# Two-layer transformer trunk with adaptive normalisation and sixteen-expert routed feed-forward

A Trainium2 kernel in raw Bass, and a series of changes to it. Each change is traced through the code, then its result is given.

The kernel runs two layers over 512 tokens: layer 0 mixes by attention and convolution, layer 1 by pooling, and each layer ends in a routed feed-forward of 16 experts. For the routing, DVE builds one-hot matrices from slot positions, PE multiplies them into small token and gate tables in PSUM, and DVE turns these into token indices and per-slot gates. Pool gathers each expert's rows from `xhat_dram` and scatter-adds the results into `h_dram`, while SP streams expert weights through four slots, three in `ring` and one in `xu`. PE, ACT and DVE walk the experts with `loop_experts`, which issues bodies either with a Python integer `e` or inside `Fori` with a loop value. Explicit semaphores order the engines against one another, and many of the counts carry an offset of `HEAD` or of the layer.

## The inputs

The reference program's inputs, by name, type and shape:

~~~text
x: float32 [1, 512, 1024]
c: float32 [1, 1024]
w_ada: float32 [2, 1024, 6144]
b_ada: float32 [2, 6144]
norm_mix: float32 [2, 1024]
norm_ffn: float32 [2, 1024]
w_in: float32 [1, 1024, 2304]
w_out: float32 [1, 1024, 1024]
sinks: float32 [1, 8]
conv_w: float32 [1, 3, 512]
w_pool: float32 [1, 4, 256, 256]
pool_scale: float32 [1, 1024]
w_router: float32 [1024, 16]
b_router: float32 [16]
w_gate: float32 [2, 16, 1024, 256]
w_up: float32 [2, 16, 1024, 256]
w_down: float32 [2, 16, 256, 1024]
norm_final: float32 [1024]
~~~

## The kernel

This version passes the check below. Parts that the changes do not touch are left out, as marked.

~~~python
from contextlib import ExitStack
import concourse.bass as bass
from concourse import mybir
F32 = mybir.dt.float32
BF16 = mybir.dt.bfloat16
I32 = mybir.dt.int32
U32 = mybir.dt.uint32
ALU = mybir.AluOpType
ACT = mybir.ActivationFunctionType
AX = mybir.AxisListType
P = 128
SEQ, D = 512, 1024
T = SEQ // P
KD = D // P
LAYERS = 2
EPS = 1e-6
MODW = 6 * D
PIECES = [(l, a) for l in range(LAYERS) for a in range(6) if l or a > 1]
NPC = len(PIECES)
ABUF = 5
PAIRS = KD // 2
HD, HEADS, KVH = 64, 8, 2
GH = HEADS // KVH
AW = HEADS * HD
K0, V0, B0, C0, X0 = AW, AW + 128, AW + 256, AW + 256 + 512, AW + 256 + 1024
CC = 4
E, EG, EPG, FF = 16, 4, 4, 256
NSLOT = 4
FAR = 4096.0
HEAD_AT = [[kv * GH + 2 * (g % 2) + g // 2 for g in range(GH)] for kv in range(KVH)]
ATT_U = T * KVH
HOT = [(0, 1), (1, 4), (4, 8), (8, 12), (12, 16)]
TABLE = [(0,), (1, 2, 3), (4, 5, 6, 7), (8, 12, 9, 13, 10, 14, 11, 15)]
TABLES = len(TABLE)
PLACE_OF = {e: at for at, e in enumerate(sum(TABLE, ()))}
TC, TOKC = 5, 2
HEAD = 1
ROUNDS = SEQ // P - 1
C_ID, C_BEF, C_DIST, C_SLOT, C_ONE, C_TOK, C_JLT, C_FST, C_PICK, C_END = (
    0, 128, 256, 512, 640, 768, 776, 792, 796, 797)
POOL_MAX = 16
M_IN, M_FIRST, M_WIDE, M_END = 0, P + POOL_MAX, P + POOL_MAX, 2 * (P + POOL_MAX)
def trunk(nc, x, c, w_ada, b_ada, norm_mix, norm_ffn, w_in, w_out, sinks, conv_w, w_pool, pool_scale,
          w_router, b_router, w_gate, w_up, w_down, norm_final, consts, pool_mats, out, mod_dram, xhat_dram, h_dram):
    ctx = ExitStack()
    with ctx:
        ctx.enter_context(nc.allow_non_contiguous_dma(reason="vectors of 1024 channels, 128k + p at partition p"))
        def sb(name, shape, dt=F32):
            return ctx.enter_context(nc.sbuf_tensor(name, shape, dt))
        def sem(name):
            return ctx.enter_context(nc.semaphore(name))
        h = sb("h", [P, T, D])
        xu = sb("xu", [P, 2 * T * D])
        xhat = xu[:, 0:T * D].rearrange("p (t d) -> p t d", t=T)
        uT = xu[:, T * D:2 * T * D].rearrange("p (k s) -> p k s", k=KD)
        cuT = xu[:, 0:CC * SEQ].rearrange("p (c s) -> p c s", c=CC)
        SLOT = 3 * KD * FF
        ring = sb("ring", [P, 3 * SLOT])
        WQKV, WC = KD * B0, KD * 512
        win_qkv = ring[:, 0:WQKV].rearrange("p (k n) -> p k n", k=KD)
        win_c, win_x, win_b = (ring[:, WQKV + i * WC:WQKV + (i + 1) * WC].rearrange("p (k n) -> p k n", k=KD)
                               for i in range(3))
        wo = ring[:, 0:KD * D].rearrange("p (c n) -> p c n", c=KD)
        WO_EARLY = WQKV // D
        def wslot(j):
            return ring[:, j * SLOT:(j + 1) * SLOT] if j < 3 else xu[:, 0:SLOT]
        def w_gu(j):
            return wslot(j)[:, 0:2 * KD * FF].rearrange("p (a k f) -> p a k f", a=2, k=KD)
        def w_dn(j):
            return wslot(j)[:, 2 * KD * FF:SLOT].rearrange("p (a d) -> p a d", a=2)
        adaw = sb("adaw", [P, ABUF, D])
        aflat = adaw[:, :, :].rearrange("p b n -> p (b n)")
        wpool = aflat[:, 0:KD * 256].rearrange("p (a n) -> p a n", a=KD)
        pmat = aflat[:, KD * 256:KD * 256 + 4 * M_END].rearrange("p (g n) -> p g n", g=4)
        acc = sb("acc", [P, 2, D])
        brow = sb("brow", [P, D])
        mrow = sb("mrow", [P, 2, 512])
        gbc = sb("gbc", [P, D])
# ... lines 79 to 81 left out
        WORK = 42 * 256
        work = sb("work", [P, WORK])
        at = [0]
        def take(n):
            at[0] += n
            assert at[0] <= WORK, at[0]
            return work[:, at[0] - n:at[0]]
        convT = take(CC * SEQ).rearrange("p (c s) -> p c s", c=CC)
        attnT = take(4 * SEQ).rearrange("p (c s) -> p c s", c=4)
# ... lines 91 to 97 left out
        PAIR = KD * 512
# ... lines 99 to 105 left out
        at[0] -= 2 * D
        sil = take(2 * FF).rearrange("p (b f) -> p b f", b=2)
        hid = take(2 * FF).rearrange("p (b f) -> p b f", b=2)
        hT = take(2 * P).rearrange("p (a s) -> p a s", a=2)
        tok_i = take(E).bitcast(U32)
# ... lines 111 to 121 left out
        def hot(e):
            return onehot[:, e // EPG % 2, :, e % EPG, :]
        small = xgT.rearrange("p b k s -> p (b k s)")
        pooled = uT
# ... lines 126 to 128 left out
        junk = work[:, 10 * D:10 * D + D // 2].bitcast(BF16)
        mixt = xu[:, 2 * D:4 * D].rearrange("p (b d) -> p b d", b=2)
        sel_tile = sb("sel_tile", [P, T * E], BF16)[:, :]
        cstb = sb("cstb", [P, 2 * P], BF16)
# ... lines 133 to 149 left out
        psA = ctx.enter_context(nc.psum_tensor("psA", [P, 1024], F32))
        ps2 = ctx.enter_context(nc.psum_tensor("ps2", [P, 512], F32))
        ps3 = ctx.enter_context(nc.psum_tensor("ps3", [P, 512], F32))
        ps4 = ctx.enter_context(nc.psum_tensor("ps4", [P, 512], F32))
        ps5 = ctx.enter_context(nc.psum_tensor("ps5", [P, 512], F32))
        psY = ctx.enter_context(nc.psum_tensor("psY", [P, 1024], F32))
# ... lines 156 to 206 left out
        onehot_ready, gates_ready = sem("onehot_ready"), sem("gates_ready")
        table_banked, table_ready = sem("table_banked"), sem("table_ready")
        flag_ready = sem("flag_ready")
        xg_clear = sem("xg_clear")
        xg_in = [sem(f"xg_in{j}") for j in range(4)]
        xT_banked, xT_act, xT_dve = sem("xT_banked"), sem("xT_act"), sem("xT_dve")
        gu_done, sil_ready, hid_ready = sem("gu_done"), sem("sil_ready"), sem("hid_ready")
# ... lines 214 to 237 left out
        N_SMALL = 5
        V_MIX, V_CONV, V_ROWS = 2 * KD, 4 * KD, 4 * KD + 3 * CC
        PROJ = [("q", i) for i in range(4)] + [("k", 0), ("v", 0)] + [(n, i) for i in range(CC) for n in "cxb"]
        ACT_SIDE = {"q", "k", "v", "c"}
        act_before = [sum(n in ACT_SIDE for n, _ in PROJ[:m]) for m in range(len(PROJ) + 1)]
        BESIDE = [([7], [8]), ([9], [10]), ([11], [12]), ([13], [14]), ([15], [16]), ([17], [])] + [([], [])] * 3
        LAG = 2
        PLACES = [5, 15] + [3, 3, 2] * 6 + [3, 2, 2, 2, 2, 1] + [0] * 3
        assert sum(PLACES) == NPC * KD
        def place_macs(i):
            at = sum(PLACES[:i])
            return range(at, at + PLACES[i])
        def place_totals(i):
            def summed(i):
                if i < 2:
                    return max(i, 0)
                return NPC if i == len(PLACES) - 1 else max(1, sum(PLACES[:i - LAG + 1]) // KD)
            return range(summed(i - 1), summed(i))
        def unit_places(u, q, what):
            return what(2 + 3 * u + q)
        LOADS = {0: ("c", C0), KD: ("x", X0), KD + 4: ("b", B0)}
        WO_AT = [5 * KD, 8 * KD]
        def mod_waits(eng, n):
            for q in (n, n - 1):
                eng.wait_ge(mod_stored[q % 2], 16 * (q // 2 + 1))
        def loop_experts(eng, body, first=0):
            for e in range(4 * first):
                body(e, e % 4, e // 4)
            with eng.Fori(first, E // 4 - 1) as i:
                for j in range(4):
                    body(4 * i + j, j, i)
            for j in range(4):
                body(E - 4 + j, j, E // 4 - 1)
        def turned_ps(e):
            return psY if isinstance(e, int) and e == 1 else psA
        block = ctx.enter_context(nc.Block())
        def overflow_sync(sp, l):
# ... lines 275 to 277 left out
            with sp.If(most > P):
                with sp.Fori(0, ROUNDS) as r:
                    with sp.Fori(0, E) as e:
                        n = r * E + e
                        gate = w_gate[l, bass.ds(e, 1)].rearrange("a (p k) f -> p (a k f)", k=KD)
                        up = w_up[l, bass.ds(e, 1)].rearrange("a (p k) f -> p (a k f)", k=KD)
                        down = w_down[l, bass.ds(e, 1)].rearrange("a (p c) d -> p (a c d)", c=2)
                        for s in (gate, up, down):
                            sp.lower_ap_dma(s)
                        sp.wait_ge(ov_dn[l], HEAD + n)
                        sp.dma_start(wslot(3)[:, 0:KD * FF], gate).then_inc(ov_w[l], 16)
                        sp.dma_start(wslot(3)[:, KD * FF:2 * KD * FF], up).then_inc(ov_w[l], 16)
                        sp.dma_start(wslot(3)[:, 2 * KD * FF:SLOT], down).then_inc(ov_w[l], 16)
                        sp.wait_ge(ov_out[l], 16 * n + 16)
                        sp.sem_inc(ov_through[l], 1)
                sp.wait_ge(ov_out[l], 16 * ROUNDS * E)
        @block.sync
        def _(sp):
            def load_ada(n):
                (l, a), k = PIECES[n // KD], n % KD
                if k == 0:
                    if n:
                        sp.wait_ge(mac_step, n - KD + 1)
                    else:
                        sp.wait_ge(brow_clear, 1)
                    sp.dma_start(brow[0:1, :], b_ada[l:l + 1, a * D:(a + 1) * D]).then_inc(bias_in, 16)
                if n >= ABUF:
                    sp.wait_ge(mac_step, n - ABUF + 1)
                elif n == 0:
                    sp.wait_ge(first_read, 3)
                sp.dma_start(adaw[:, n % ABUF, :], w_ada[l, :, a * D:(a + 1) * D].rearrange("(p k) n -> p k n", k=KD)
                             [:, k]).then_inc(ada_in[n % ABUF], 16)
            def load_expert(l, e, j, which=None):
                which = e if which is None else which
                gate = w_gate[l, bass.ds(which, 1)].rearrange("a (p k) f -> p (a k f)", k=KD)
                up = w_up[l, bass.ds(which, 1)].rearrange("a (p k) f -> p (a k f)", k=KD)
                down = w_down[l, bass.ds(which, 1)].rearrange("a (p c) d -> p (a c d)", c=2)
                if not isinstance(which, int):
                    for s in (gate, up, down):
                        sp.lower_ap_dma(s)
                if isinstance(e, int) and l * E + e < NSLOT:
                    pass
                else:
                    sp.wait_ge(dn_done, HEAD + l * E + e - 3)
                flat = wslot(j)
                sp.dma_start(flat[:, 0:KD * FF], gate).then_inc(gu_in[j], 16)
                sp.dma_start(flat[:, KD * FF:2 * KD * FF], up).then_inc(gu_in[j], 16)
                sp.dma_start(flat[:, 2 * KD * FF:SLOT], down).then_inc(dn_in[j], 16)
            for q in ov_through:
                sp.sem_inc(q, HEAD)
            for t in range(T):
                sp.dma_start(h[:, t, :], x[0, t * P:(t + 1) * P, :]).then_inc(x_in[t], 16)
            wsrc = w_in[0].rearrange("(k p) n -> p k n", p=P)
            for q in range(PAIRS):
                if q == 3:
                    sp.wait_ge(first_read, 1)
                src = w_ada[0].rearrange("(p j) (a n) -> p j a n", j=KD, n=D)[:, :, 0:2, q * 2 * P:(q + 1) * 2 * P]
                for half in range(2):
                    for a in range(2):
                        sp.dma_start(first_w[q][:, 4 * half:4 * half + 4, a], src[:, 4 * half:4 * half + 4, a]
# ... lines 338 to 341 left out
                if n in LOADS:
                    name, at0 = LOADS[n]
                    dst = {"c": win_c, "x": win_x, "b": win_b}[name]
                    sp.dma_start(dst, wsrc[:, :, at0:at0 + 512]).then_inc(win_in[name], 16)
                if n == WO_AT[0]:
                    sp.wait_ge(proj_ready, 6)
                    sp.dma_start(wo[:, 0:WO_EARLY], wo_src[:, 0:WO_EARLY]).then_inc(wout_in, 16)
                if n == WO_AT[1]:
                    sp.wait_ge(proj_ready, 16)
                    sp.dma_start(wo[:, WO_EARLY:], wo_src[:, WO_EARLY:]).then_inc(wout_in, 16)
                load_ada(n)
            sp.wait_ge(proj_ready, len(PROJ))
            load_expert(0, 2, 2)
            sp.wait_ge(mac_step, NPC * KD)
            sp.dma_start(wpool, w_pool[0].rearrange("g (c p) n -> p (g c) n", p=P)).then_inc(wpool_in, 16)
            sp.dma_start(pmat, pool_mats).then_inc(wpool_in, 16)
            sp.dma_start(psc, pool_scale.partition_broadcast(P).rearrange("p a d -> p (a d)")).then_inc(wpool_in, 16)
            for l in range(LAYERS):
                for t in range(T):
                    sp.wait_ge(xhat_ready, (2 * l + 1) * T + t + 1)
                    sp.dma_start(h_dram[l][t * P:(t + 1) * P, :], h[:, t, :]).then_inc(h_stored, 16)
                    sp.dma_start(xhat_dram[l][t * P:(t + 1) * P, :], xhat[:, t, :]).then_inc(xhat_stored, 16)
                if l == 0:
                    sp.wait_ge(mix_banked, T)
                    for e in range(2):
                        load_expert(0, e, e)
                if l == 0:
                    sp.wait_ge(xg_in[3], 16)
                sp.wait_ge(xhat_stored, 16 * T * (l + 1))
                sp.wait_ge(logits_ready, T * (l + 1))
                load_expert(l, 3, 3)
                for j in range(4):
                    load_expert(l, 4 + j, j)
                with sp.Fori(2, E // 4) as i:
                    for j in range(4):
                        load_expert(l, 4 * i + j, j, 2 * i + 4 + j // 2 + 4 * (j % 2))
                overflow_sync(sp, l)
                for j in range(2):
                    sp.wait_ge(y_out[j], 8 * E * (l + 1))
                for t in range(T):
                    sp.dma_start(h[:, t, :], h_dram[l][t * P:(t + 1) * P, :]).then_inc(h_back[t], 16)
                if l == 0:
                    for e in range(3):
                        load_expert(1, e, e)
            for t in range(T):
                sp.wait_ge(out_ready, t + 1)
# ... lines 388 to 390 left out
        def _(pool):
# ... lines 392 to 399 left out
            def load_gate(l, half):
                off = (3 * half + 2) * D
                mod_waits(pool, PIECES.index((l, 3 * half + 2)))
                pool.dma_start(gbc[:, :] if half else gmix[l], mod_dram[l:l + 1, off:off + D].partition_broadcast(P)
                               .rearrange("p a d -> p (a d)")).then_inc(gbc_in, 16)
# ... lines 405 to 414 left out
            for l in range(LAYERS):
# ... lines 416 to 431 left out
                def scatter(e):
# ... lines 433 to 439 left out
                    pool.indirect_dma_start(
                        out=h_dram[l], out_offset=bass.IndirectOffsetOnAxis(tok_i[:, e:e + 1], 0),
                        in_=yrow[:, e % 2, :], in_offset=None, bounds_check=SEQ - 1, oob_is_err=False,
                        compute_op=ALU.add).then_inc(y_out[e % 2], 16)
                for e in range(E):
                    for i in range(TABLES):
                        if e == PLACE_OF[TABLE[i][0]]:
                            pool.wait_ge(table_ready, l * TABLES + i + 1)
                    if e >= 4:
                        pool.wait_ge(xT_banked, l * E + e - 3)
                    pool.indirect_dma_start(
                        out=xg[:, e % 4, :], out_offset=None, in_=xhat_dram[l],
                        in_offset=bass.IndirectOffsetOnAxis(tok_i[:, e:e + 1], 0),
                        bounds_check=SEQ - 1, oob_is_err=False).then_inc(xg_in[e % 4], 16)
                    if e >= 3:
                        scatter(e - 3)
# ... lines 456 to 462 left out
                with pool.If(most > P):
                    with pool.Fori(0, ROUNDS * E) as n:
                        pool.wait_ge(ov_idx[l], n + 1)
                        pool.reg_add(bound, zero, SEQ - 1)
                        pool.indirect_dma_start(
                            out=xg[:, 0, :], out_offset=None, in_=xhat_dram[l],
                            in_offset=bass.IndirectOffsetOnAxis(ovtok[:, 0:1], 0),
                            bounds_check=bound, oob_is_err=False).then_inc(ov_xg[l], 16)
# ... lines 471 to 477 left out
        def _(act):
            alink = [0]
            def link(ins):
                alink[0] += 1
                ins.then_inc(link_act, 1)
                act.wait_ge(link_act, alink[0])
# ... lines 484 to 502 left out
            def root_ahead():
                act.activation(idle[:, 0:1], eps[:, 0:1], ACT.Sqrt)
# ... lines 505 to 517 left out
            def raw_half(t):
                act.wait_ge(uT_banked, 2 * t + 1)
                act.activation(uT[:, 0:KD // 2, t * P:(t + 1) * P],
                               first_ps[2 * t % 6].rearrange("p (k s) -> p k s", k=KD // 2), ACT.Copy
                               ).then_inc(uT_act, 1)
            def first_rows(q):
                act.wait_ge(first_read, q + 1)
                if q >= 2:
                    act.wait_ge(first_col, q - 1)
                act.activation(mrow[:, q % 2, :], ps5[:, :], ACT.Copy).then_inc(first_row, 1)
# ... lines 528 to 577 left out
            def share(u):
                act.wait_ge(rden_ready, u + 1)
                lo = 0 if u // KVH else P
                for g in range(GH):
                    ins = act.activation(prob[:, u % 2, g, lo:], prob[:, u % 2, g, lo:], ACT.Copy,
                                         scale=sm[:, u % 2, 4, g:g + 1])
                ins.then_inc(prob_ready, 1)
# ... lines 585 to 592 left out
            def empty_att(b):
                act.wait_ge(att_banked, KVH * (b + 1))
                act.activation(attnT[:, :, b * P:(b + 1) * P], ps4[:, :].rearrange("p (c s) -> p c s", c=4),
                               ACT.Copy).then_inc(att_ready, 1)
# ... lines 597 to 619 left out
            def expert_loop(l):
                def xT_half(e, j, i):
                    act.wait_ge(xT_banked, l * E + e + 1)
                    for k in range(KD // 2):
                        ins = act.activation(xgT[:, j % 2, k, :], turned_ps(e)[:, k * P:(k + 1) * P], ACT.Identity,
                                             scale=scl[:, 2 * l + 1, k:k + 1], bias=modc[:, 2 * l + 1, 0, k:k + 1])
                    ins.then_inc(xT_act, 1)
                def silu(e, j, i):
                    act.wait_ge(gu_done, l * E + e + 1)
                    act.activation(sil[:, j % 2, :], gu_ps[j % 2][:, 0:FF], ACT.Silu).then_inc(sil_ready, 1)
                def body(e, j, i):
                    static = isinstance(e, int)
                    if not static or e + 1 < E:
# ... lines 633 to 647 left out
                with act.If(most > P):
                    with act.Fori(0, ROUNDS * E) as n:
# ... lines 650 to 655 left out
                        act.wait_ge(ov_gu[l], n + 1)
                        act.activation(sil[:, 0, :], ps3[:, 0:FF], ACT.Silu).then_inc(ov_sil[l], 1)
                        act.wait_ge(ov_hb[l], n + 1)
                        act.activation(hT.rearrange("p a s -> p (a s)"), ps2[:, 0:2 * P], ACT.Copy
# ... lines 660 to 690 left out
        def _(dve):
            dlink = [0]
            def link(ins):
                dlink[0] += 1
                ins.then_inc(link_dve, 1)
                dve.wait_ge(link_dve, dlink[0])
# ... lines 697 to 708 left out
            def norm(s, t):
                dve.wait_ge(std_done, s * T + t + 1)
                link(dve.reciprocal(rstd[:, t:t + 1], rstd[:, t:t + 1]))
                dve.tensor_scalar(xhat[:, t, :], h[:, t, :], rstd[:, t:t + 1], None, ALU.mult
                                  ).then_inc(xhat_ready, 1)
            def scales(s):
                dve.wait_ge(modc_in[s], 16 if s == 2 else 32)
                dve.scalar_tensor_tensor(scl[:, s, :], modc[:, s, 1, :], 1.0, normc[:, s, :], ALU.add, ALU.mult
                                         ).then_inc(scl_ready, 1)
                dve.wait_ge(scl_ready, PAIRS + s)
            def raw_half(t):
                dve.wait_ge(uT_banked, 2 * t + 2)
                dve.tensor_copy(uT[:, KD // 2:KD, t * P:(t + 1) * P],
                                first_ps[(2 * t + 1) % 6].rearrange("p (k s) -> p k s", k=KD // 2)
                                ).then_inc(uT_dve, 1)
            def first_bias():
                dve.wait_ge(vcol_banked, 1)
                dve.tensor_copy(modc[:, 0, :, :], ps4[:, 32:32 + 2 * KD].rearrange("p (a k) -> p a k", a=2))
                dve.tensor_copy(cvw[:, :, :], ps4[:, 32 + V_CONV:32 + V_ROWS].rearrange("p (j c) -> p j c", j=3))
                link(dve.tensor_copy(normc[:, 0:3:2, :],
                                     ps4[:, 32 + V_MIX:32 + V_CONV].rearrange("p (l k) -> p l k", l=2)))
# ... lines 730 to 743 left out
            def spread(s, t):
                dve.wait_ge(tile_banked, 2 * (s // 2 * T + t) + 2)
                for q in range(KD // 2):
                    k = KD // 2 + q
                    ins = dve.tensor_scalar(uT[:, k, t * P:(t + 1) * P], tile_ps[1][:, q * P:(q + 1) * P],
                                            scl[:, s, k:k + 1], modc[:, s, 0, k:k + 1], ALU.mult, ALU.add)
                ins.then_inc(uT_dve, 1)
            def mix_in(t):
                dve.wait_ge(mix_banked, t + 1)
                link(dve.tensor_tensor(mixt[:, t % 2, :], mix_ps[t][:, :], gmix[0], ALU.mult))
                dve.tensor_tensor(h[:, t, :], h[:, t, :], mixt[:, t % 2, :], ALU.add
                                  ).then_inc(h_ready, 1)
            def spread_pool(half):
                for q in (1, 3):
                    k = half * KD // 2 + q
                    dve.wait_ge(pool_banked, k + 1)
                    dve.tensor_scalar(pooled[:, k, :], pool_ps[half][q], scl[:, 2, k:k + 1], None, ALU.mult
                                      ).then_inc(pooled_dve, 1)
            def pool_in(half, t):
                dve.wait_ge(mix_banked, T + half * T + t + 1)
                part = h[:, t, half * 512:(half + 1) * 512]
                ins = dve.tensor_tensor(part, part, pool_ps[half][t], ALU.add)
                if half:
                    ins.then_inc(h_ready, 1)
# ... lines 768 to 829 left out
            def divide(u):
                pb = u % 2
                dve.wait_ge(exp_done, u + 1)
                link(dve.tensor_tensor(sm[:, pb, 2, :], sm[:, pb, 2, :], sm[:, pb, 3, :], ALU.add))
                dve.reciprocal(sm[:, pb, 4, :], sm[:, pb, 2, :]).then_inc(rden_ready, 1)
# ... lines 835 to 862 left out
            def tiny(n, at0):
                return small[:, at0:at0 + n]
# ... lines 865 to 878 left out
            def route(l):
# ... lines 880 to 919 left out
                link(dve.scalar_tensor_tensor(posm, pos3, 1.0, sel3, ALU.add, ALU.mult))
                link(dve.tensor_scalar(posm, posm, -1.0, None, ALU.add))
                one_hots(l, 0)
                tokens(l, 0)
                one_hots(l, 1)
                tokens(l, 1)
                dve.tensor_reduce(maxn[:, l:l + 1], ps2[:, T * E:T * E + E], AX.X, ALU.max)
                link(dve.tensor_tensor(ws, sig_tile, sel, ALU.mult))
# ... lines 928 to 930 left out
                link(dve.reciprocal(wsum, wsum))
                gt3 = gate.rearrange("p (t e) -> p t e", t=T)
                rs3 = rest.rearrange("p (t e) -> p t e", t=T)
                link(dve.tensor_tensor(gt3, ws3, wsum.unsqueeze(2).broadcast_to([P, T, E]), ALU.mult))
# ... lines 935 to 938 left out
                dve.tensor_copy(rtab[:, :, :, 4], rs3).then_inc(gates_ready, 1)
            def one_hots(l, i):
                e0, e1 = HOT[i]
                dve.tensor_tensor(
                    onehot[:, e0 // EPG % 2, :, e0 % EPG:e0 % EPG + e1 - e0],
                    cst[:, C_SLOT:C_SLOT + P].unsqueeze(1).unsqueeze(1).broadcast_to([P, T, e1 - e0, P]),
                    posm[:, :, e0:e1].unsqueeze(3).broadcast_to([P, T, e1 - e0, P]),
                    ALU.is_equal).then_inc(onehot_ready, 1)
            def tokens(l, i):
                n = len(TABLE[i])
                at0 = PLACE_OF[TABLE[i][0]]
                t3 = tab[:, 0:n * TOKC].rearrange("p (e c) -> p e c", c=TOKC)
                dve.wait_ge(table_banked, l * TABLES + i + 1)
                link(dve.tensor_copy(tab[:, 0:n * TOKC], table_ps[i][:, at0 * TOKC:(at0 + n) * TOKC]))
                dve.scalar_tensor_tensor(tok_i[:, at0:at0 + n], t3[:, :, 0], FAR, t3[:, :, 1], ALU.add, ALU.add
                                         ).then_inc(table_ready, 1)
                dve.wait_ge(table_ready, l * TABLES + i + 1)
            def gates(l, half):
                n = E // 2
                cols = slice(half * n, half * n + n)
                t3 = tab[:, 0:n * 3].rearrange("p (e c) -> p e c", c=3)
                dve.wait_ge(table_banked, l * TABLES + half + 3)
                link(dve.tensor_copy(tab[:, 0:n * 3], ps5[:, 64 + half * 3 * n:64 + (half + 1) * 3 * n]))
                link(dve.tensor_tensor(gslot[:, cols], t3[:, :, 0], t3[:, :, 1], ALU.add))
                link(dve.tensor_tensor(gslot[:, cols], gslot[:, cols], t3[:, :, 2], ALU.add))
            def expert_loop(l):
                def xT_half(e, j, i):
                    dve.wait_ge(xT_banked, l * E + e + 1)
                    for k in range(KD // 2, KD):
                        ins = dve.tensor_scalar(xgT[:, j % 2, k, :], turned_ps(e)[:, k * P:(k + 1) * P],
                                                scl[:, 2 * l + 1, k:k + 1], modc[:, 2 * l + 1, 0, k:k + 1],
                                                ALU.mult, ALU.add)
                    ins.then_inc(xT_dve, 1)
                def times_up(e, j, i):
                    dve.wait_ge(sil_ready, l * E + e + 1)
                    dve.tensor_tensor(hid[:, j % 2, :], sil[:, j % 2, :], gu_ps[j % 2][:, FF:2 * FF], ALU.mult
                                      ).then_inc(hid_ready, 1)
                def body(e, j, i):
                    static = isinstance(e, int)
                    if not static or e + 1 < E:
                        dve.wait_ge(hT_banked, HEAD + l * E + e)
                        times_up(e + 1, j + 1, i)
                    if static and e == 0:
                        gates(l, 1)
                        tokens(l, 3)
                    if not static or e + 2 < E:
                        dve.wait_ge(gu_done, l * E + e + 1)
                        xT_half(e + 2, j, i)
                    dve.wait_ge(dn_done, HEAD + l * E + e + 1)
                    if not static or l * E + e >= 2:
                        dve.wait_ge(y_out[j % 2], 16 * (l * (E // 2) + 2 * i + j // 2))
                    for a in range(2):
                        ins = dve.scalar_tensor_tensor(yrow[:, j % 2, a * 512:(a + 1) * 512],
                                                       psY[:, a * 512:(a + 1) * 512], gslot[:, bass.ds(e, 1)],
                                                       gbc[:, a * 512:(a + 1) * 512], ALU.mult, ALU.mult)
                    ins.then_inc(y_ready, 1)
                xT_half(0, 0, 0)
                xT_half(1, 1, 0)
                one_hots(l, 2)
                gates(l, 0)
                tokens(l, 2)
                times_up(0, 0, 0)
                one_hots(l, 3)
                one_hots(l, 4)
                dve.wait_ge(gbc_in, 16 * (2 * l + 2))
                loop_experts(dve, body, first=1)
                dve.wait_ge(flag_ready, l + 1)
                most = dve.value_load(flag[0:1, l:l + 1], min_val=0, max_val=SEQ)
                with dve.If(most > P):
                    dve.wait_ge(y_out[1], 8 * E * (l + 1))
                    with dve.Fori(0, ROUNDS) as r:
                        dve.wait_ge(ov_link[l], HEAD + r * (1 + 2 * E))
                        dve.tensor_scalar(posm, posm, float(-P), None, ALU.add).then_inc(ov_link[l], 1)
                        with dve.Fori(0, E) as e:
                            n = r * E + e
                            dve.wait_ge(ov_link[l], HEAD + r * (1 + 2 * E) + 1 + 2 * e)
# ... lines 1015 to 1028 left out
                            dve.wait_ge(ov_sil[l], n + 1)
                            dve.tensor_tensor(hid[:, 0, :], sil[:, 0, :], ps3[:, FF:2 * FF], ALU.mult
                                              ).then_inc(ov_hid[l], 1)
                            dve.wait_ge(ov_dn[l], HEAD + n + 1)
# ... lines 1033 to 1076 left out
        def _(pe):
            def keep_clock(count, bank=psY[:, 0:512]):
                for _ in range(count):
                    pe.matmul(bank, ident, cst[:, 0:512], start=True, stop=True)
# ... lines 1081 to 1107 left out
            def first_cols(q):
                pe.wait_ge(first_row, q + 1)
                for i in range(4):
                    ins = pe.matmul(ps4[:, 4 * q + i:4 * q + i + 1], mrow[:, q % 2, i * P:(i + 1) * P],
                                    cst[:, C_PICK:C_PICK + 1], start=True, stop=True)
                ins.then_inc(first_col, 1)
            def first_product(k, ms):
                if k % 2 == 0:
                    pe.wait_ge(win_in[k // 2], 16)
                pe.wait_ge(uT_ready, k + 1)
                for m in ms:
                    name, i = PROJ[m]
                    if name == "v":
                        for t in range(T):
                            ins = pe.matmul(first_ps[m][:, t * P:(t + 1) * P], uT[:, k, t * P:(t + 1) * P],
                                            win_qkv[:, k, V0:V0 + P], start=(k == 0 and t == 0),
                                            stop=(k == KD - 1), skip_group_check=True)
                    else:
                        at0 = K0 if name == "k" else i * P
                        ins = pe.matmul(first_ps[m], win_qkv[:, k, at0:at0 + P], uT[:, k, :], start=(k == 0),
                                        stop=(k == KD - 1))
                    if k == KD - 1:
                        ins.then_inc(proj_ready, 1)
# ... lines 1131 to 1140 left out
            def turned_wait(s, t, half):
                if s == 1 and t:
                    pe.wait_ge(uT_dve if half else uT_act, T + t)
                if s == 3 and t:
                    pe.wait_ge(uT_dve if half else uT_act, 2 * T + t)
# ... lines 1146 to 1280 left out
            def pool_out(half, t):
                if t == 0:
                    pe.wait_ge(wpool_ready, 1)
                    pe.wait_ge(pooled_act, 2 * (half + 1))
                    pe.wait_ge(pooled_dve, 2 * (half + 1))
                for g in range(2):
                    for q in range(2):
                        k = half * KD // 2 + 2 * g + q
                        ins = pe.matmul(pool_ps[half][t][:, g * 256:(g + 1) * 256], pooled[:, k, t * P:(t + 1) * P],
                                        wpool[:, k, :], start=(q == 0), stop=(q == 1))
                ins.then_inc(mix_banked, 1)
            def route(l):
                keep_clock(4)
                pe.wait_ge(sel_ready, l + 1)
                pe.wait_ge(cstb_ready, 1)
                for t in range(T + 1):
                    for q in range(min(t + 1, T)):
                        ins = pe.matmul(ps2[:, t * E:(t + 1) * E], cstb[:, 0:P] if q == t else cstb[:, P:2 * P],
                                        sel_tile[:, q * E:(q + 1) * E], start=(q == 0), stop=(q == min(t, T - 1)))
                ins.then_inc(pos_ready, 1)
                pe.wait_ge(row_copied, NPC)
                token_table(l, 0)
                keep_clock(1)
                token_table(l, 1)
            def token_table(l, i):
                pe.wait_ge(onehot_ready, l * len(HOT) + (len(HOT) if i == TABLES - 1 else i + 1))
                if i >= 2:
                    pe.wait_ge(table_ready, l * TABLES + (3 if i == 3 else 1))
                for e in TABLE[i]:
                    at0 = PLACE_OF[e] * TOKC
                    for t in range(T):
                        ins = pe.matmul(table_ps[i][:, at0:at0 + TOKC], hot(e)[:, t, :], rtab[:, t, e, 0:TOKC],
                                        start=(t == 0), stop=(t == T - 1))
                if i < 2:
                    ins.then_inc(table_banked, 1)
                else:
                    gate_table(l, i - 2)
            def gate_table(l, half):
                pe.wait_ge(gates_ready, l + 1)
                for e in sum(TABLE[3:] if half else TABLE[:3], ()):
                    at0 = 64 + PLACE_OF[e] * 3
                    for t in range(T):
                        ins = pe.matmul(ps5[:, at0:at0 + 3], hot(e)[:, t, :], rtab[:, t, e, TOKC:TC],
                                        start=(t == 0), stop=(t == T - 1))
                ins.then_inc(table_banked, 1)
            def expert_loop(l):
                def turn_in(e, j, i):
                    pe.wait_ge(xg_in[j % 4], 16 * (l * (E // 4) + i + 1))
                    if not isinstance(e, int) or l * E + e > 1:
                        done = l * E if isinstance(e, int) and e == 1 else l * E + e
                        pe.wait_ge(xT_act, done)
                        pe.wait_ge(xT_dve, done)
                    for k in range(KD):
                        ins = pe.transpose(turned_ps(e)[:, k * P:(k + 1) * P],
                                           xg[:, j % 4, :].rearrange("p (a k) -> p k a", k=KD)[:, k, :], ident)
                    ins.then_inc(xT_banked, 1)
                def first_product(e, j, i):
                    pe.wait_ge(xT_act, l * E + e + 1)
                    pe.wait_ge(xT_dve, l * E + e + 1)
                    pe.wait_ge(gu_in[j % 4], 32 * (l * (E // 4) + i + 1))
                    for k in range(KD):
                        ins = pe.matmul(gu_ps[j % 2][:, :].rearrange("p (a f) -> p a f", a=2), xgT[:, j % 2, k, :],
                                        w_gu(j % 4)[:, :, k, :], start=(k == 0), stop=(k == KD - 1))
                    ins.then_inc(gu_done, 1)
                def body(e, j, i):
                    static = isinstance(e, int)
                    if not static or e + 1 < E:
                        pe.wait_ge(hid_ready, HEAD + l * E + e)
                        first_product(e + 1, j + 1, i + (j + 1) // 4)
                    if static and e == 0:
                        token_table(l, 3)
                    pe.wait_ge(hid_ready, HEAD + l * E + e + 1)
                    pe.wait_ge(hT_ready, HEAD + l * E + e)
                    for q in range(2):
                        ins = pe.transpose(ps2[:, q * P:(q + 1) * P],
                                           hid[:, j % 2, :].rearrange("p (a c) -> p c a", c=2)[:, q, :], ident)
                    ins.then_inc(hT_banked, 1)
                    if not static or e + 2 < E:
                        turn_in(e + 2, j + 2, i + (j + 2) // 4)
                    pe.wait_ge(hT_ready, HEAD + l * E + e + 1)
                    pe.wait_ge(y_ready, HEAD + l * E + e)
                    pe.wait_ge(dn_in[j], 16 * (l * (E // 4) + i + 1))
                    for a in range(2):
                        for q in range(2):
                            ins = pe.matmul(psY[:, a * 512:(a + 1) * 512], hT[:, q, :],
                                            w_dn(j)[:, q, a * 512:(a + 1) * 512], start=(q == 0), stop=(q == 1))
                    ins.then_inc(dn_done, 1)
                keep_clock(4)
                turn_in(0, 0, 0)
                turn_in(1, 1, 0)
                first_product(0, 0, 0)
                token_table(l, 2)
                loop_experts(pe, body, first=1)
                pe.wait_ge(flag_ready, l + 1)
                most = pe.value_load(flag[0:1, l:l + 1], min_val=0, max_val=SEQ)
                with pe.If(most > P):
                    with pe.Fori(0, ROUNDS * E) as n:
                        pe.wait_ge(ov_oh[l], n + 1)
                        for t in range(T):
                            ins = pe.matmul(ps4[:, 0:TC], onehot_ov[:, t, :], ovr[:, t, :],
                                            start=(t == 0), stop=(t == T - 1))
                        ins.then_inc(ov_tab[l], 1)
                        pe.wait_ge(ov_xg[l], 16 * n + 16)
                        for k in range(KD):
                            ins = pe.transpose(psA[:, k * P:(k + 1) * P],
# ... lines 1386 to 1404 left out
            for l in range(LAYERS):
# ... lines 1406 to 1416 left out
                else:
                    pe.wait_ge(h_back[0], 16)
                    keep_clock(1)
                    for half in range(2):
                        pool_half(half)
# ... lines 1422 to 1433 left out
_INS = ['x', 'c', 'w_ada', 'b_ada', 'norm_mix', 'norm_ffn', 'w_in', 'w_out', 'sinks', 'conv_w', 'w_pool', 'pool_scale',
        'w_router', 'b_router', 'w_gate', 'w_up', 'w_down', 'norm_final']
def _constants():
# ... lines 1437 to 1439 left out
    a[:, C_ID:C_ID + P] = np.eye(P)
    a[:, C_BEF:C_BEF + P] = p[:, None] < p[None, :]
    dist = p[:, None] + P - np.arange(2 * P)[None, :]
    a[:, C_DIST:C_DIST + 2 * P] = np.where((dist >= 0) & (dist < P), dist, 1e30)
    a[:, C_SLOT:C_SLOT + P] = p[None, :]
    a[:, C_ONE:C_ONE + P] = 1.0
    tok = np.zeros((P, T, 2), np.float32)
    tok[:, :, 0] = p[:, None]
    tok[:, :, 1] = P * np.arange(T)[None, :] - FAR
    a[:, C_TOK:C_TOK + 8] = tok.reshape(P, 8)
    j = np.arange(4)
    a[:, C_JLT:C_JLT + 16] = (j[None, :] < j[:, None]).reshape(1, 16)
    a[:, C_FST:C_FST + 4] = 4 - j
    a[0:P:32, C_PICK] = 1.0
    return a
def _pool_matrices():
    import numpy as np
    a = np.zeros((P, 4, M_END), np.float32)
    read, to = np.arange(P)[:, None], np.arange(P)[None, :]
    for g in range(4):
        w = 2 << g
        inside = (read <= to) & (read > to - w)
        a[:, g, M_IN:M_IN + P] = np.where(inside, 1.0 / w, 0.0) - (read == to)
        first = np.where(inside, 1.0 / np.minimum(to + 1, w), 0.0) - (read == to)
        a[:, g, M_FIRST:M_FIRST + P] = first
        onward = np.where(read - P > to - w, 1.0 / w, 0.0)[:, 0:POOL_MAX]
        a[:, g, M_IN + P:M_IN + M_WIDE] = onward
        a[:, g, M_FIRST + P:M_FIRST + M_WIDE] = onward
    return a
def kernel(**inputs):
    import numpy as _np
# ... lines 1471 to 1474 left out
    for name in _INS:
        a = _np.ascontiguousarray(inputs[name])
        arrays[f"in_{name}_dram"] = a
        args.append(nc.dram_tensor(f"in_{name}_dram", a.shape, mybir.dt.from_np(a.dtype), kind="ExternalInput").ap())
    arrays["constants"] = _constants()
    args.append(nc.dram_tensor("constants", (P, C_END), F32, kind="ExternalInput").ap())
    arrays["pool_matrices"] = _pool_matrices()
    args.append(nc.dram_tensor("pool_matrices", (P, 4, M_END), F32, kind="ExternalInput").ap())
    args.append(nc.dram_tensor("out_dram", (1, SEQ, D), F32, kind="ExternalOutput").ap())
    args.append(nc.dram_tensor("mod_dram", (LAYERS, MODW), F32, kind="Internal").ap())
    args.append([nc.dram_tensor(f"xhat_dram{l}", (SEQ, D), F32, kind="Internal").ap() for l in range(LAYERS)])
    args.append([nc.dram_tensor(f"h_dram{l}", (SEQ, D), F32, kind="Internal").ap() for l in range(LAYERS)])
# ... lines 1487 to 1489 left out
~~~

## The check

Each version is built for the chip and then run in the instruction-level simulator with its race detector on. The run must end, and the outputs must be finite and agree with the reference within bounds. A version can fail by a data race (a PSUM bank conflict among them), a semaphore race, a deadlock, NaN or inf, wrong values, a read of memory that it has not written, or a refusal by the build. The simulator fills memory that was never written with NaN and refuses most reads of bytes that still belong to an earlier tile.

## Change 1, to the kernel above

~~~diff
--- before.py
+++ after.py
@@ -1290,7 +1290,6 @@
                                         wpool[:, k, :], start=(q == 0), stop=(q == 1))
                 ins.then_inc(mix_banked, 1)
             def route(l):
-                keep_clock(4)
                 pe.wait_ge(sel_ready, l + 1)
                 pe.wait_ge(cstb_ready, 1)
                 for t in range(T + 1):
@@ -1299,9 +1298,8 @@
                                         sel_tile[:, q * E:(q + 1) * E], start=(q == 0), stop=(q == min(t, T - 1)))
                 ins.then_inc(pos_ready, 1)
                 pe.wait_ge(row_copied, NPC)
-                token_table(l, 0)
-                keep_clock(1)
-                token_table(l, 1)
+                for i in range(2):
+                    token_table(l, i)
             def token_table(l, i):
                 pe.wait_ge(onehot_ready, l * len(HOT) + (len(HOT) if i == TABLES - 1 else i + 1))
                 if i >= 2:
@@ -1365,12 +1363,12 @@
                             ins = pe.matmul(psY[:, a * 512:(a + 1) * 512], hT[:, q, :],
                                             w_dn(j)[:, q, a * 512:(a + 1) * 512], start=(q == 0), stop=(q == 1))
                     ins.then_inc(dn_done, 1)
-                keep_clock(4)
+                keep_clock(1)
                 turn_in(0, 0, 0)
                 turn_in(1, 1, 0)
                 first_product(0, 0, 0)
                 token_table(l, 2)
-                loop_experts(pe, body, first=1)
+                loop_experts(pe, body)
                 pe.wait_ge(flag_ready, l + 1)
                 most = pe.value_load(flag[0:1, l:l + 1], min_val=0, max_val=SEQ)
                 with pe.If(most > P):
~~~

The change drops the keep_clock calls in PE's route, shortens the one opening PE's expert_loop, and calls loop_experts(pe, body) without first=1, so experts 0 to 3 run inside Fori. Two things are to be checked: whether PE still issues token_table(l, 3), bringing table_banked to the count gates(l, 1) awaits, and whether psY and psA transposes stay ordered against their readers with body's e dynamic.

With `first=0`, `loop_experts` issues no body before `with eng.Fori(first, E // 4 - 1) as i:`. Experts 0 to 11 then have a loop value for `e`, and only 12 to 15 an int. PE's `if static and e == 0:` is false on every pass, and `token_table(l, 3)` has no other call. In layer 0 `table_banked` gets one increment from table 0, one from table 1 and one from `gate_table(l, 0)`: 3. DVE keeps `first=1`, so it does enter `gates(l, 1)`, which waits for 0 + 1 + 3 = 4.

`turned_ps` picks psY only for int 1, turned before the loop. `body` turns experts 2 onward into psA behind the same `xT_act` and `xT_dve` waits, so the transposes stay ordered.

The circle closes at expert 1. DVE sits in `gates(0, 1)`. PE finishes expert 0 and, in `first_product` for expert 2, waits for `xT_dve` 3. That increment is DVE's `xT_half(e + 2, j, i)`, placed after `gates(l, 1)`. PE's next `table_banked` increment is layer 1's `token_table(l, 0)`, behind this loop. Neither engine moves.

Verdict: it deadlocks.

Result: the version deadlocked.

~~~text
DeadlockException: Deadlock detected!
simulate(): machine quiescent with 9 timeline(s) still parked — deadlock:
  Core 0: DVE waits for PE, PE waits for DVE.
  The program has branches, so an instruction said to be still to come may never run.
  Core 0: DVE is stuck at I-2329 (TensorCopy, kernel.py:961): table_banked (Sem192) is 3 and must be >= 4. PE I-4425 (Matmult, kernel.py:1310) would add 1, but comes 360 instructions after I-3969, where PE is stuck; 2 more instructions would add to it.
  Core 0: PE is stuck at I-3969 (EventSemaphore, just before kernel.py:1340): xT_dve (Sem202) is 2 and must be >= 3. DVE I-2345 (TensorScalarPtr, kernel.py:968) would add 1, but comes 10 instructions after I-2329, where DVE is stuck; 21 more instructions would add to it.
[cut]
~~~

## Change 2, to the kernel above

~~~diff
--- before.py
+++ after.py
@@ -1290,7 +1290,6 @@
                                         wpool[:, k, :], start=(q == 0), stop=(q == 1))
                 ins.then_inc(mix_banked, 1)
             def route(l):
-                keep_clock(4)
                 pe.wait_ge(sel_ready, l + 1)
                 pe.wait_ge(cstb_ready, 1)
                 for t in range(T + 1):
@@ -1299,9 +1298,8 @@
                                         sel_tile[:, q * E:(q + 1) * E], start=(q == 0), stop=(q == min(t, T - 1)))
                 ins.then_inc(pos_ready, 1)
                 pe.wait_ge(row_copied, NPC)
-                token_table(l, 0)
-                keep_clock(1)
-                token_table(l, 1)
+                for i in range(2):
+                    token_table(l, i)
             def token_table(l, i):
                 pe.wait_ge(onehot_ready, l * len(HOT) + (len(HOT) if i == TABLES - 1 else i + 1))
                 if i >= 2:
@@ -1349,6 +1347,7 @@
                         first_product(e + 1, j + 1, i + (j + 1) // 4)
                     if static and e == 0:
                         token_table(l, 3)
+                        gate_table(l, 1)
                     pe.wait_ge(hid_ready, HEAD + l * E + e + 1)
                     pe.wait_ge(hT_ready, HEAD + l * E + e)
                     for q in range(2):
@@ -1365,12 +1364,13 @@
                             ins = pe.matmul(psY[:, a * 512:(a + 1) * 512], hT[:, q, :],
                                             w_dn(j)[:, q, a * 512:(a + 1) * 512], start=(q == 0), stop=(q == 1))
                     ins.then_inc(dn_done, 1)
-                keep_clock(4)
+                keep_clock(1)
                 turn_in(0, 0, 0)
                 turn_in(1, 1, 0)
                 first_product(0, 0, 0)
                 token_table(l, 2)
-                loop_experts(pe, body, first=1)
+                gate_table(l, 0)
+                loop_experts(pe, body)
                 pe.wait_ge(flag_ready, l + 1)
                 most = pe.value_load(flag[0:1, l:l + 1], min_val=0, max_val=SEQ)
                 with pe.If(most > P):
~~~

The change trims PE's keep_clock calls, adds explicit gate_table calls after token_table(l, 2) and token_table(l, 3), and drops first=1 from PE's loop_experts. Two things are to be checked: whether each table_banked increment stands for the one table DVE then reads, with no PE write to ps5 during that read, and whether token_table(l, 3) is issued before gates(l, 1) and tokens(l, 3) read its results.

`token_table(l, 2)` already ends in `gate_table(l, i - 2)`, which is `gate_table(l, 0)`. The added call repeats it: 8 experts times 4 tiles, 32 matmuls into columns 64 to 87 of ps5, and one more increment. In layer 0 `table_banked` is 2 after tables 0 and 1, 3 after the first gate table and 4 after the repeat. DVE's `gates(l, 0)` waits for 3 and then copies ps5 columns 64 to 87. The repeat's only wait, `pe.wait_ge(gates_ready, l + 1)`, was met by the first call. Nothing holds its 32 matmuls behind DVE's copy, so PE writes the bank that DVE is reading. The Trainium skill's "PSUM — Partial Sum Buffer" gives this pairing as a hardware collision with corrupted reads.

At the second place, PE's loop has no int `e` of 0, so `token_table(l, 3)` is never issued. The repeat's increment would let `gates(l, 1)` pass at 4 without its table. DVE calls `gates(l, 0)` ahead of its loop and `gates(l, 1)` inside it, so the race on ps5 is met first.

Verdict: it fails with a data race.

Result: the version failed with a data race.

~~~text
PsumBankConflict: PSUM bank conflict (core 0): DVE READ(ps5) and the earlier PE WRITE(ps5) both use PSUM bank 5, partitions 0-31, and nothing orders them: the earlier instruction is PE instruction #670 and engine DVE is only synchronized with PE instructions through #645. Two engines may not access one 2048-byte PSUM bank within the same 32-partition quadrant at the same time, reads included and whether or not their bytes overlap (here partitions 0-127 on PE and 0-127 on DVE): the bank is one single-ported RAM per partition and the hardware does not arbitrate. On trn2 the NEFF runs to completion and NRT reports TRAINIUM_NC_ERROR_TYPE_PSUM_COLLISION (NRT_EXEC_COMPLETED_WITH_ERR, code 1004), a colliding read can return corrupted data and a colliding Activation or DVE write is mostly dropped; measured for every pairing of a PE write, an Activation read or write and a DVE read or write in one block, clean across quadrants and across banks. Order the two with a semaphore wait, or put them on different banks. (neuron-cc's scheduler fences such pairs, in a pass concourse does not run; Tile serializes the accesses to each PSUM bank.)
[cut]
~~~

## Change 3, to the kernel above

~~~diff
--- before.py
+++ after.py
@@ -995,11 +995,11 @@
                 xT_half(0, 0, 0)
                 xT_half(1, 1, 0)
                 one_hots(l, 2)
+                tokens(l, 2)
+                one_hots(l, 3)
                 gates(l, 0)
-                tokens(l, 2)
+                one_hots(l, 4)
                 times_up(0, 0, 0)
-                one_hots(l, 3)
-                one_hots(l, 4)
                 dve.wait_ge(gbc_in, 16 * (2 * l + 2))
                 loop_experts(dve, body, first=1)
                 dve.wait_ge(flag_ready, l + 1)
@@ -1290,7 +1290,6 @@
                                         wpool[:, k, :], start=(q == 0), stop=(q == 1))
                 ins.then_inc(mix_banked, 1)
             def route(l):
-                keep_clock(4)
                 pe.wait_ge(sel_ready, l + 1)
                 pe.wait_ge(cstb_ready, 1)
                 for t in range(T + 1):
@@ -1299,13 +1298,10 @@
                                         sel_tile[:, q * E:(q + 1) * E], start=(q == 0), stop=(q == min(t, T - 1)))
                 ins.then_inc(pos_ready, 1)
                 pe.wait_ge(row_copied, NPC)
-                token_table(l, 0)
-                keep_clock(1)
-                token_table(l, 1)
+                for i in range(2):
+                    token_table(l, i)
             def token_table(l, i):
                 pe.wait_ge(onehot_ready, l * len(HOT) + (len(HOT) if i == TABLES - 1 else i + 1))
-                if i >= 2:
-                    pe.wait_ge(table_ready, l * TABLES + (3 if i == 3 else 1))
                 for e in TABLE[i]:
                     at0 = PLACE_OF[e] * TOKC
                     for t in range(T):
@@ -1365,7 +1361,7 @@
                             ins = pe.matmul(psY[:, a * 512:(a + 1) * 512], hT[:, q, :],
                                             w_dn(j)[:, q, a * 512:(a + 1) * 512], start=(q == 0), stop=(q == 1))
                     ins.then_inc(dn_done, 1)
-                keep_clock(4)
+                keep_clock(1)
                 turn_in(0, 0, 0)
                 turn_in(1, 1, 0)
                 first_product(0, 0, 0)
~~~

The change trims PE's keep_clock calls, removes token_table's table_ready wait, and interleaves tokens, gates and one_hots differently at the start of DVE's expert_loop. Two things are to be checked: whether onehot_ready alone keeps token_table's writes to table_ps behind DVE's reads of earlier tables, and whether one_hots(l, 3) and one_hots(l, 4) overwrite onehot only after gate_table(l, 0) has read it.

In `tokens`, the copy out of `table_ps[i]` is under `link`, which makes DVE wait for its completion, and `dve.wait_ge(table_ready, l * TABLES + i + 1)` closes the function. `token_table(l, 2)` needs `onehot_ready` at 5l + 3, the increment of `one_hots(l, 2)`, which DVE issues after `tokens(l, 0)` and `tokens(l, 1)` have ended. `token_table(l, 3)` needs 5l + 5, from `one_hots(l, 4)`, behind `tokens(l, 2)` and the linked ps5 copy of `gates(l, 0)`. So the one-hot counts imply the removed `table_ready` counts 4l + 1 and 4l + 3.

`HOT[3]` is experts 8 to 11, landing in half 0 of `onehot`; `HOT[4]` is 12 to 15, in half 1. `gate_table(l, 0)` reads both halves for experts 0 to 7, and its last matmul raises `table_banked` to 4l + 3. The Trainium skill's "TensorE: Matmul & The Clock Gate" has matmuls complete in program order, so that count covers all 32. `tokens(l, 2)` waits for it before `one_hots(l, 3)`, so both overwrites follow the reads. `times_up(0, 0, 0)` comes later still, and PE awaits its `hid_ready` only after `token_table(l, 3)`.

Verdict: it passes the check.

Result: the version passed the check.

## Change 4, to the kernel above

~~~diff
--- before.py
+++ after.py
@@ -63,7 +63,7 @@
         wo = ring[:, 0:KD * D].rearrange("p (c n) -> p c n", c=KD)
         WO_EARLY = WQKV // D
         def wslot(j):
-            return ring[:, j * SLOT:(j + 1) * SLOT] if j < 3 else xu[:, 0:SLOT]
+            return ring[:, (2 - j) * SLOT:(3 - j) * SLOT] if j < 3 else xu[:, 0:SLOT]
         def w_gu(j):
             return wslot(j)[:, 0:2 * KD * FF].rearrange("p (a k f) -> p a k f", a=2, k=KD)
         def w_dn(j):
@@ -307,7 +307,7 @@
                     sp.wait_ge(first_read, 3)
                 sp.dma_start(adaw[:, n % ABUF, :], w_ada[l, :, a * D:(a + 1) * D].rearrange("(p k) n -> p k n", k=KD)
                              [:, k]).then_inc(ada_in[n % ABUF], 16)
-            def load_expert(l, e, j, which=None):
+            def load_expert(l, e, j, which=None, parts="gud"):
                 which = e if which is None else which
                 gate = w_gate[l, bass.ds(which, 1)].rearrange("a (p k) f -> p (a k f)", k=KD)
                 up = w_up[l, bass.ds(which, 1)].rearrange("a (p k) f -> p (a k f)", k=KD)
@@ -320,9 +320,12 @@
                 else:
                     sp.wait_ge(dn_done, HEAD + l * E + e - 3)
                 flat = wslot(j)
-                sp.dma_start(flat[:, 0:KD * FF], gate).then_inc(gu_in[j], 16)
-                sp.dma_start(flat[:, KD * FF:2 * KD * FF], up).then_inc(gu_in[j], 16)
-                sp.dma_start(flat[:, 2 * KD * FF:SLOT], down).then_inc(dn_in[j], 16)
+                if "g" in parts:
+                    sp.dma_start(flat[:, 0:KD * FF], gate).then_inc(gu_in[j], 16)
+                if "u" in parts:
+                    sp.dma_start(flat[:, KD * FF:2 * KD * FF], up).then_inc(gu_in[j], 16)
+                if "d" in parts:
+                    sp.dma_start(flat[:, 2 * KD * FF:SLOT], down).then_inc(dn_in[j], 16)
             for q in ov_through:
                 sp.sem_inc(q, HEAD)
             for t in range(T):
@@ -351,7 +354,8 @@
                     sp.dma_start(wo[:, WO_EARLY:], wo_src[:, WO_EARLY:]).then_inc(wout_in, 16)
                 load_ada(n)
             sp.wait_ge(proj_ready, len(PROJ))
-            load_expert(0, 2, 2)
+            load_expert(0, 0, 0)
+            load_expert(0, 1, 1, parts="ud")
             sp.wait_ge(mac_step, NPC * KD)
             sp.dma_start(wpool, w_pool[0].rearrange("g (c p) n -> p (g c) n", p=P)).then_inc(wpool_in, 16)
             sp.dma_start(pmat, pool_mats).then_inc(wpool_in, 16)
@@ -363,9 +367,10 @@
                     sp.dma_start(xhat_dram[l][t * P:(t + 1) * P, :], xhat[:, t, :]).then_inc(xhat_stored, 16)
                 if l == 0:
                     sp.wait_ge(mix_banked, T)
-                    for e in range(2):
-                        load_expert(0, e, e)
+                    load_expert(0, 1, 1, parts="g")
                 if l == 0:
+                    sp.wait_ge(xg_in[0], 16)
+                    load_expert(0, 2, 2)
                     sp.wait_ge(xg_in[3], 16)
                 sp.wait_ge(xhat_stored, 16 * T * (l + 1))
                 sp.wait_ge(logits_ready, T * (l + 1))
@@ -1290,7 +1295,7 @@
                                         wpool[:, k, :], start=(q == 0), stop=(q == 1))
                 ins.then_inc(mix_banked, 1)
             def route(l):
-                keep_clock(4)
+                keep_clock(3)
                 pe.wait_ge(sel_ready, l + 1)
                 pe.wait_ge(cstb_ready, 1)
                 for t in range(T + 1):
@@ -1365,7 +1370,7 @@
                             ins = pe.matmul(psY[:, a * 512:(a + 1) * 512], hT[:, q, :],
                                             w_dn(j)[:, q, a * 512:(a + 1) * 512], start=(q == 0), stop=(q == 1))
                     ins.then_inc(dn_done, 1)
-                keep_clock(4)
+                keep_clock(2)
                 turn_in(0, 0, 0)
                 turn_in(1, 1, 0)
                 first_product(0, 0, 0)
~~~

The change reverses the three ring slots in wslot, splits load_expert into parts, reorders layer 0's first expert loads, and shortens two keep_clock calls. Two things are to be checked: whether wslot(2) and the gate part of wslot(1) are written only after the last read of wo, and whether the early loads into wslot(0) and the rest of wslot(1) touch only ring bytes no longer needed.

`SLOT` is 6144 columns and `wo` is `ring` 0 to 8191. `wslot(2)` is now 0 to 6143, and the gate part of `wslot(1)`, 2048 columns, is 6144 to 8191. Both loads stand on SP after `sp.wait_ge(mix_banked, T)`. Layer 1's `pool_in` counts from `T + half * T + t + 1`, so the first 4 increments are layer 0's `wo` products, and these are complete. The wait on `xg_in[0]` is safe: Pool's gathers 0 to 3 have no `xT_banked` wait and precede `scatter(0)`.

After `sp.wait_ge(proj_ready, len(PROJ))`, all 18 projections are done. The early loads fill 8192 to 12287 (up and down of `wslot(1)`) and 12288 to 18431 (`wslot(0)`). Those columns held `win_c`, `win_x` and `win_b`, no longer needed, and `wo` ends below them.

PE awaits `gu_in[1]` at 32, the sum of the split up and gate loads. By the Trainium skill's "DMA: Bandwidth & Descriptors" a DMA's full 16 means that all its data has landed, and 32 takes both loads in full, so both are present. `w_gu` and `w_dn` address through the same `wslot`.

Verdict: it passes the check.

Result: the version passed the check.

## Change 5, on top of change 3

~~~diff
--- before.py
+++ after.py
@@ -995,11 +995,11 @@
                 xT_half(0, 0, 0)
                 xT_half(1, 1, 0)
                 one_hots(l, 2)
+                gates(l, 0)
                 tokens(l, 2)
+                times_up(0, 0, 0)
                 one_hots(l, 3)
-                gates(l, 0)
                 one_hots(l, 4)
-                times_up(0, 0, 0)
                 dve.wait_ge(gbc_in, 16 * (2 * l + 2))
                 loop_experts(dve, body, first=1)
                 dve.wait_ge(flag_ready, l + 1)
@@ -1302,6 +1302,8 @@
                     token_table(l, i)
             def token_table(l, i):
                 pe.wait_ge(onehot_ready, l * len(HOT) + (len(HOT) if i == TABLES - 1 else i + 1))
+                if i >= 2:
+                    pe.wait_ge(table_ready, l * TABLES + (3 if i == 3 else 1))
                 for e in TABLE[i]:
                     at0 = PLACE_OF[e] * TOKC
                     for t in range(T):
~~~

The change puts gates(l, 0) before tokens(l, 2) and times_up before the last two one_hots on DVE, and gives token_table a table_ready wait for i >= 2. Two things are to be checked: whether every table_ready count PE awaits is reached without DVE first needing that table's table_banked, and whether one_hots(l, 3) and one_hots(l, 4) overwrite onehot only after gate_table(l, 0) has read it.

`token_table(l, 2)` awaits `table_ready` 4l + 1, which `tokens(l, 0)` gives in DVE's `route` after `table_banked` 4l + 1. That count comes from `token_table(l, 0)`, which has no `table_ready` wait. `token_table(l, 3)` awaits 4l + 3 from `tokens(l, 2)`, which needs `table_banked` 4l + 3, raised at the end of `token_table(l, 2)`. Each wait names an earlier table. Table 3 also needs `onehot_ready` 5l + 5, now behind `times_up(0, 0, 0)`. That awaits `sil_ready` 16l + 1, and ACT's `silu` awaits `gu_done` 16l + 1 from `first_product(0, 0, 0)`, which PE issues before `token_table(l, 2)`. No wait leads back to table 3.

`one_hots(l, 3)` rewrites half 0 of `onehot`, experts 0 to 3, and `one_hots(l, 4)` half 1, experts 4 to 7. `gate_table(l, 0)` reads both, and its last matmul raises `table_banked` to 4l + 3; matmuls complete in program order. In the version it starts from, `tokens(l, 2)` met that count first. Here `gates(l, 0)` waits for 4l + 3, ahead of both one-hot writes, so the reads are finished.

Verdict: it passes the check.

Result: the version passed the check.
